# A change to a kernel

A Trainium2 kernel in raw Bass. Each change is traced through the code before it is run; then its result is given, and at the end why.

## The inputs

From the reference program:

~~~python
D_MODEL = 1024
BATCH = 1
SEQ = 1024
DEPTH = 2
GRID_W = 64
CTX_LEN = 256
CONV_WIDTH = 512
CONV_K = 3
N_HEADS = 8
N_KV_HEADS = 2
GROUP = N_HEADS // N_KV_HEADS
HEAD_DIM = 64
ATTN_WIDTH = N_HEADS * HEAD_DIM
KV_WIDTH = N_KV_HEADS * HEAD_DIM
WINDOW = 128
BLOCK = 128
ROPE_THETA = 10000.0
ROPE_FREQS = HEAD_DIM // 4
EPS = 1e-6
NEG = -1e30
IN_COLS = 4 * CONV_WIDTH + 2 * ATTN_WIDTH + 2 * KV_WIDTH + 2 * D_MODEL
kernel_name = "hybrid_conv_swa_dit_block"
_drawn_inputs = setup_inputs
def setup_inputs(seed: int = 0) -> dict:
    key = jax.random.key(seed)
    ks = jax.random.split(key, 14)
    nrm = jax.random.normal
    f32 = jnp.float32
    return {
        "x": nrm(ks[0], (BATCH, SEQ, D_MODEL), f32),
        "c": nrm(ks[1], (BATCH, D_MODEL), f32),
        "ctx": nrm(ks[2], (BATCH, CTX_LEN, D_MODEL), f32),
        "c_ctx": nrm(ks[3], (D_MODEL,), f32),
        "norm_w": 1.0 + 0.02 * nrm(ks[4], (DEPTH, D_MODEL), f32),
        "w_mod": nrm(ks[5], (DEPTH, D_MODEL, 3 * D_MODEL), f32) * (0.5 * D_MODEL ** -0.5),
        "b_mod": 0.01 * nrm(ks[6], (DEPTH, 3 * D_MODEL), f32),
        "w_in": nrm(ks[7], (DEPTH, D_MODEL, IN_COLS), f32) * D_MODEL ** -0.5,
        "conv_w": nrm(ks[8], (DEPTH, CONV_K, CONV_WIDTH), f32) * CONV_K ** -0.5,
        "w_a_out": nrm(ks[9], (DEPTH, CONV_WIDTH, D_MODEL), f32) * CONV_WIDTH ** -0.5,
        "w_b_out": nrm(ks[10], (DEPTH, ATTN_WIDTH, D_MODEL), f32) * ATTN_WIDTH ** -0.5,
        "attn_sink": 0.5 * nrm(ks[11], (DEPTH, N_HEADS), f32),
        "w_o": nrm(ks[12], (DEPTH, D_MODEL, D_MODEL), f32) * D_MODEL ** -0.5,
        "final_norm_w": 1.0 + 0.02 * nrm(ks[13], (D_MODEL,), f32),
    }
def setup_inputs(seed=0):
    import zlib
    import numpy as np
    out = dict(_drawn_inputs(seed))
    spreads = {}
    factors = {'ctx': 5.613, 'norm_w': 7.302, 'b_mod': 6.476, 'attn_sink': 8.0, 'final_norm_w': 2.742}
    for name, (base, spread) in spreads.items():
        noise = np.random.default_rng([zlib.crc32(name.encode()), seed]).standard_normal(out[name].shape)
        drawn = base * np.exp(spread * noise) if base else spread * noise
        out[name] = __import__('jax').numpy.asarray(drawn.astype(out[name].dtype))
    for name, factor in factors.items():
        out[name] = (out[name] * factor).astype(out[name].dtype)
    return out
~~~

## The kernel

This version passes the check below. Parts that the changes do not touch are left out, as marked.

~~~python
import concourse.bass as bass
import numpy as np
from concourse import mybir
from contextlib import ExitStack
F32 = mybir.dt.float32
F32R = mybir.dt.float32r
BF16 = mybir.dt.bfloat16
ACT = mybir.ActivationFunctionType
ALU = mybir.AluOpType
AX = mybir.AxisListType
D, SEQ, CTX, DEPTH, GRID_W = 1024, 1024, 256, 2, 64
CONV, CONV_K, HEADS, KV_HEADS, HD = 512, 3, 8, 2, 64
ATT, BLK, EPS, NEG = HEADS * HD, 128, 1e-6, -1e30
SCALE = HD ** -0.5
P = 128
KT = D // P
CT = CONV // P
PAIRS = HEADS // 2
# ... lines 19 to 31 left out
SHIFT_SCALE = 2 * D // MG
class Stream:
    def __init__(self, name, tokens, key0):
        self.name, self.T, self.key0 = name, tokens, key0
        self.chunks = [(o, min(CH, tokens - o)) for o in range(0, tokens, CH)]
        self.nch = len(self.chunks)
# ... lines 38 to 47 left out
LAT = Stream("lat", SEQ, 0)
CTXS = Stream("ctx", CTX, SEQ)
SIDE_TILES = 3
LEAD, FIRST = 4, 10
def fills(st):
    todo = [(t, c, k) for t in range(SIDE_TILES) for c in range(st.nch) for k in range(KT)]
    first = LEAD + FIRST
    out = [(todo[LEAD:first], [], [], todo[:LEAD])]
    at = first
    for b in range(1, st.blocks + 1):
        n = first + (len(todo) - first) * b // st.blocks - at
# ... lines 59 to 61 left out
        out.append((part[:a1], part[a1:a1 + a2], part[a1 + a2:], []))
# ... lines 63 to 70 left out
BODY = {"kv": [1, 1], "attn": [1] * 4, "mixb": [2, 2], "conv": [1] * 4, "mixa": [1, 1, 2] * 2,
        "wout": [1, 1]}
START = {"att_done": 1, "mod_part": 1, "exp_done": 1, "m_done": 1, "pt_copied": 1, "pt_done": 2, "qk_done": 1,
         "tap_done": 1, "slot_read": 1, "av_done": 1, "gb_out": 16}
class Phase:
    def __init__(self, kind, st, layer, base, tile0, slot0, round0, av0):
        self.kind, self.st, self.layer, self.base = kind, st, layer, base
        self.tile0, self.slot0, self.round0, self.av0 = tile0, slot0, round0, av0
def mod_groups(ph):
    if ph.kind != "conv" or ph.layer > 0:
        return 0, 0, 0
    first, layer = (0, 1) if ph.st is LAT else (SHIFT_SCALE, 0)
    return (MODS * P // MG - first) // CT, first, layer
# ... lines 84 to 102 stand in the diff
    for kind, st, layer in order:
        out.append(Phase(kind, st, layer, dict(count), tile, slot, rnd, av))
        n = st.nch if st else 0
        tiles = slots = rounds = avs = 0
        gain = {}
        if kind == "mod":
            gain = {"mod_done": 1}
            if layer == 0:
                gain.update({"row_ready": SHIFT_SCALE, "row_copied": SHIFT_SCALE,
# ... lines 112 to 120 stand in the diff
                    gain["x_spilled"] = 16
        elif kind == "kv":
            tiles, slots, rounds = 2, 2 * n, n
            gain = {"stack_hi": n, "stack_lo": n}
        elif kind == "attn":
            tiles, slots = 4 * PAIRS, 4 * PAIRS * n
            rounds = avs = PAIRS * st.round_of(st.blocks)
            nb = PAIRS * st.blocks
            gain = {"stack_hi": PAIRS * n, "stack_lo": PAIRS * n, "vcur_ready": PAIRS,
                    "qk_done": nb, "max_ready": nb, "negm_ready": nb, "sinkin_ready": nb,
                    "exp_done": 2 * nb, "den_ready": 2 * nb, "rden_ready": 2 * nb,
                    "p_ready": 2 * nb, "att_half": nb, "att_done": nb,
                    "gate_tanh": PAIRS * n, "yb_done": PAIRS}
        elif kind == "mixb":
            tiles, slots = KT // 2, KT * n
            gain = {"y_hi": CT, "y_lo": CT}
        elif kind == "conv":
            tiles, slots = 4 * CT, 4 * CT * n
            gain = {"halo_zero": 1, "gate_tanh": CT * n, "tap_done": 4 * CT,
                    "y_hi": CT * n, "y_lo": CT * n}
            groups = CT * mod_groups(out[-1])[0]
            gain.update({"wmt_in": 16 * groups, "row_ready": groups, "row_copied": groups})
            if groups:
                gain.update({"row_turned": CT, "mod_part": CT})
# ... lines 145 to 153 stand in the diff
                gain["out_scaled"] = KT * n
        if kind in ("load", "wout"):
            gain.update({"acc_zero": 1, "sq_ready": KT * n, "sq_added": KT * n})
        if kind in ("kv", "attn") and st.lat:
            r = n if kind == "kv" else PAIRS * n
            gain.update({"rope_shuf": r, "rope_sin": r, "rope_cos": r, "rope_out": r})
        gain["w_hi"] = gain["w_lo"] = tiles
        gain["mm_done"] = slots
        gain["pt_done"] = gain["pt_hi"] = gain["pt_copied"] = rounds
        for k, v in gain.items():
            count[k] = count.get(k, 0) + v
        tile, slot, rnd, av = tile + tiles, slot + slots, rnd + rounds, av + avs
    return out, tile, sorted(count)
def hybrid_block(nc, x, c, ctx, c_ctx, norm_w, w_mod, b_mod, w_in, conv_w, w_a_out, w_b_out,
                 attn_sink, w_o, final_norm_w, cos_t, sin_t, out):
    phases, n_tiles, counters = make_phases()
    stack = ExitStack()
    with stack:
        def sb(name, shape, dt=F32):
            return stack.enter_context(nc.sbuf_tensor(name, shape, dt))
        def zone(*sets):
            made = {}
            for n, tensors in enumerate(sets):
# ... lines 177 to 247 left out
        vec_rows, head_start, sq, hn, x_rows = (
            z4[n] for n in ("vec_rows", "head_start", "sq", "hn", "x_rows"))
        tgb, tga, gm, cu, yv, th = (z4[n] for n in ("tgb", "tga", "gm", "cu", "yv", "th"))
        v_cur, rraw, rsh, rout = (z4[n] for n in ("v_cur", "rraw", "rsh", "rout"))
        szb, gst = z4["szb"], z4["gst"]
        vraw = gst[:, 0]
        acc = {"lat": z4["acc_lat"], "ctx": acc_ctx}
# ... lines 255 to 266 left out
        sem = {n: new_sem(n) for n in counters}
# ... lines 268 to 277 left out
        w_in_v, w_a_v, w_b_v, w_o_v, w_mod_v = (
            w.rearrange("l (k p) n -> l p k n", p=P) for w in (w_in, w_a_out, w_b_out, w_o, w_mod))
        def count(i, per, first):
            if type(i) is int:
                return max(i * per + first, 0)
            assert first > 0
            return i * per + first
        def at(name, ph, more=0, i=0, per=0):
            return count(i, per, ph.base.get(name, 0) + more)
        def slots_at(ph, s, i=0, per=0):
            return count(i, per, ph.slot0 + s + 1)
        def bank(ph, s):
            return (ph.slot0 + s) % 2
        def reads_at(ph, s, i=0, per=0):
# ... lines 292 to 297 stand in the diff
            r = ph.st.round_of(ph.st.blocks)
            assert r % 2 == 0 and ph.av0 % 2 == 0 and ph.slot0 % 2 == 0 and ph.tile0 % 2 == 0
            return r
        def x_made(ph):
            made = next(p for p in phases if (p.kind, p.st, p.layer) == ("wout", LAT, ph.layer - 1))
            return (made.slot0 + KT * made.st.nch) // 2 + START["slot_read"]
        def s_of(ph):
            return 0 if ph.st.lat else 1
        def by_pair(eng, turn):
            with eng.Fori(0, KV_HEADS) as g:
# ... lines 308 to 310 left out
        def _(sp):
            def load_tile(ph, j, src, i=0, per=0):
                n = ph.tile0 + j
                sp.wait_ge(sem["w_lo"], count(i, per, n - 1))
                dst = raw[:, n % 2, :].rearrange("p (k n) -> p k n", k=src.shape[1])
                sp.dma_start(dst, src).then_inc(raw_in[n % 2], 16)
# ... lines 317 to 320 left out
            def cols(w, layer, col, n=P):
                if type(col) is not int:
                    place(col, 1)
                return w[layer][:, :, bass.ds(col, n)]
# ... lines 325 to 334 left out
            sp.dma_start(cos_s[:], cos_t).then_inc(tab_in, 16)
            sp.dma_start(sin_s[:], sin_t).then_inc(tab_in, 16)
            for ph in phases:
                L, st = ph.layer, ph.st
                if ph.kind == "mod":
                    for g in range(SHIFT_SCALE if L == 0 else 0):
                        sp.wait_ge(sem["row_ready"], at("row_ready", ph, g - 3))
                        sp.dma_start(wm[:, g % 4], w_mod_v[L][:, :, g * MG:(g + 1) * MG])\
                            .then_inc(wm_in[g % 4], 16)
                elif ph.kind == "load":
# ... lines 345 to 358 stand in the diff
                        sp.wait_ge(sem["xt_copied"], at("xt_copied", ph))
                        if L:
                            for b in range(2):
                                sp.wait_ge(slot_read[b], x_made(ph))
                        sp.dma_start(x_keep, xs[:]).then_inc(sem["x_spilled"], 16)
                elif ph.kind == "attn":
                    with sp.Fori(0, PAIRS) as i:
                        load_tile(ph, 0, cols(w_in_v, L, i * P + C_Q), i, 4)
                        load_tile(ph, 1, cols(w_in_v, L, i * P + C_ZB), i, 4)
                        load_tile(ph, 2, cols(w_in_v, L, i * (2 * P) + C_GB), i, 4)
                        load_tile(ph, 3, cols(w_in_v, L, i * (2 * P) + (C_GB + P)), i, 4)
                elif ph.kind == "mixb":
                    for t in range(2):
                        load_tile(ph, t, cols(w_b_v, L, 2 * t * P, 2 * P))
# ... lines 373 to 375 left out
                    for d in range(KT):
# ... lines 377 to 380 left out
                        if d in (1, 2):
                            load_tile(ph, d + 1, cols(w_b_v, L, 2 * (d + 1) * P, 2 * P))
                elif ph.kind == "conv":
                    G, g0, ML = mod_groups(ph)
                    with sp.Fori(0, CT) as i:
                        for j, col in enumerate((C_C, C_U, C_Z, C_B)):
                            load_tile(ph, j, cols(w_in_v, L, i * P + col), i, 4)
                            q = j - 1
                            if not 0 <= q < G:
                                continue
                            src = cols(w_mod_v, ML, i * (G * MG) + (g0 + q) * MG, MG)
# ... lines 392 to 396 left out
                elif ph.kind == "mixa":
                    with sp.Fori(0, 2) as i:
                        for h in range(2):
                            for e in range(2):
                                load_tile(ph, 3 * h + e,
                                          cols(w_in_v, L, i * (4 * P) + (C_GA + (2 * h + e) * P)),
                                          i, 6)
                            load_tile(ph, 3 * h + 2,
                                      cols(w_a_v, L, i * (4 * P) + 2 * h * P, 2 * P), i, 6)
                elif ph.kind == "wout":
                    for j in range(KT):
                        if st.lat or j >= 2:
                            load_tile(ph, j, cols(w_o_v, L, j * P))
# ... lines 410 to 418 left out
                elif ph.kind == "final":
# ... lines 420 to 427 left out
        def _(pool):
# ... lines 429 to 435 left out
            for at_, (s, v) in enumerate(started):
# ... lines 437 to 452 left out
            def rope_sin(ph, n, i=0, per=0):
                off, w = ph.st.chunks[n]
# ... lines 455 to 460 left out
            for ph in phases:
                L, st, n = ph.layer, ph.st, ph.st.nch if ph.st else 0
                if ph.kind == "norm":
                    for r, (c_, k) in enumerate((c_, k) for c_ in range(n) for k in range(KT)):
                        off, w = st.chunks[c_]
                        if r % 3 == 2:
                            continue
# ... lines 468 to 471 left out
                elif ph.kind == "load" or not st or not st.lat:
                    continue
                elif ph.kind == "kv":
# ... lines 475 to 478 left out
                elif ph.kind == "attn":
                    def pool_pair(i, g, ph=ph, st=st, n=n):
# ... lines 481 to 484 left out
                        for b, parts in enumerate(fills(st)):
# ... lines 486 to 489 left out
                elif ph.kind in ("mixb", "conv", "mixa", "wout"):
                    turns, per = {"mixb": (2, 2), "conv": (CT, 4), "mixa": (2, 6),
                                  "wout": (KT // 2, 2)}[ph.kind]
# ... lines 493 to 498 left out
        def _(act):
# ... lines 500 to 507 left out
            def square(ph, r, k, c_, i=0, per=0):
                st = ph.st
                off, w = st.chunks[c_]
# ... lines 511 to 516 left out
            first_kv = next(p for p in phases if p.kind == "kv")
            for ph in phases:
                L, st, n = ph.layer, ph.st, ph.st.nch if ph.st else 0
                if ph.kind == "mod":
                    for g in range(SHIFT_SCALE if L == 0 else 0):
                        act.wait_ge(sem["row_ready"], at("row_ready", ph, g + 1))
                        act.wait_ge(sem["row_turned"], at("row_turned", ph, g - 1))
                        act.activation(mrow0[:, g % 2], pS[0:2, (g % 2) * CH:(g % 2) * CH + MG],
                                       ACT.Copy).then_inc(sem["row_copied"], 1)
                    if L == 0:
                        high_part(first_kv, -2)
                        high_part(first_kv, -1)
                elif ph.kind == "load":
                    for c_ in range(n):
                        blocks = min(st.blocks, (c_ + 1) * CH // P)
# ... lines 532 to 538 stand in the diff
                        act.activation(acc[st.name][:, off:off + w], pS[:, c_ * CH:c_ * CH + w],
# ... lines 540 to 545 stand in the diff
                        act.wait_ge(sem["hn_ready"], at("hn_ready", ph, r + 1))
                        h = hn[:, r % 4, 0:w]
                        act.activation(h, h, ACT.Identity,
                                       bias=modv[:, L, k, s_of(ph):s_of(ph) + 1])\
                            .then_inc(sem["hf_ready"], 1)
                        act.wait_ge(sem["hf_ready"], at("hf_ready", ph, r + 1))
                        act.activation(hH[:, k, off:off + w], h, ACT.Copy)\
                            .then_inc(sem["hh_ready"], 1)
                elif ph.kind == "final":
                    act.preload_act_table(ACT.Sqrt)
                    for c_ in range(n):
                        rows = slice(c_ * CH // P, (c_ + 1) * CH // P)
                        act.wait_ge(sem["sum_done"], at("sum_done", ph, c_ + 1))
                        act.activation(rstd[:, rows], pS[:, c_ * CH:c_ * CH + CH // P], ACT.Sqrt,
                                       bias=eps[:, 0:1], scale=1.0 / D)\
                            .then_inc(sem["rms_ready"], 1)
                    for b in range(SEQ // P):
                        act.wait_ge(sem["rstd_ready"], at("rstd_ready", ph, b * P // CH + 1))
# ... lines 564 to 567 left out
                elif ph.kind == "kv":
                    def v_high(c_, ph=ph, st=st):
                        off, w = st.chunks[c_]
# ... lines 571 to 576 left out
                    for c_, (off, w) in enumerate(st.chunks):
                        act.wait_ge(sem["mm_done"], slots_at(ph, c_))
                        act.wait_ge(sem["hl_pool"], at("hl_pool", ph))
                        act.wait_ge(sem["hl_dve"], at("hl_dve", ph))
# ... lines 581 to 586 left out
                    for c_, (off, w) in enumerate(st.chunks):
                        s = n + c_
                        act.wait_ge(sem["mm_done"], slots_at(ph, s))
                        free = "rope_out" if st.lat else "stack_lo"
# ... lines 591 to 600 left out
                        cols = slice(st.key0 + off, st.key0 + off + w)
                        for g in range(KV_HEADS):
                            for half in (0, HD):
                                last = act.activation(kH[half:half + HD, g, cols],
                                                      r[g * HD:(g + 1) * HD, 0:w], ACT.Copy)
                        last.then_inc(sem["stack_hi"], 1)
                elif ph.kind == "attn":
                    nb, R, steps = st.blocks, av_turn(ph), fills(st)
                    act.wait_ge(sem["x_spilled"], at("x_spilled", ph))
                    def act_pair(i, g, ph=ph, st=st, n=n, nb=nb, R=R, steps=steps):
                        def take_q(c_):
                            off, w = st.chunks[c_]
                            act.wait_ge(sem["mm_done"], slots_at(ph, c_, i, 4 * n))
                            free = "rope_out" if st.lat else "stack_lo"
# ... lines 615 to 617 left out
                        def stack_q(c_):
                            off, w = st.chunks[c_]
# ... lines 620 to 636 left out
                        def side_slot(t, c_):
                            off, w = st.chunks[c_]
# ... lines 639 to 670 left out
                        for b, parts in enumerate(steps):
# ... lines 672 to 700 left out
                elif ph.kind == "mixb":
# ... lines 702 to 708 left out
                elif ph.kind == "conv":
# ... lines 710 to 718 left out
                    with act.Fori(0, CT) as i:
                        for c_, (off, w) in enumerate(st.chunks):
# ... lines 721 to 727 left out
                        for c_, (off, w) in enumerate(st.chunks):
# ... lines 729 to 738 left out
                        for c_, (off, w) in enumerate(st.chunks):
# ... lines 740 to 744 left out
                elif ph.kind == "mixa":
                    act.wait_ge(sem["y_lo"], at("y_lo", ph))
                    with act.Fori(0, 2) as i:
                        for h in range(2):
                            for e in range(2):
                                for c_, (off, w) in enumerate(st.chunks):
                                    s = (4 * h + e) * n + c_
                                    act.wait_ge(sem["mm_done"], slots_at(ph, s, i, 8 * n))
                                    act.wait_ge(sem["m_done"],
                                                at("m_done", ph, 2 * h * n, i, 4 * n))
                                    act.activation(tga[:, e, off:off + w], pp[:, bank(ph, s), 0:w],
                                                   ACT.Tanh, scale=0.5)\
# ... lines 757 to 768 stand in the diff
                                act.wait_ge(slot_read[bank(ph, j * n + c_)],
                                            reads_at(ph, j * n + c_, i, 2 * n))
                                square(ph, j * n + c_, i * 2 + j, c_, i, 2 * n)
                            if more:
                                high_part(ph, j, i)
                    if ph.tile0 + KT == n_tiles:
                        with act.Fori(0, KT // 2 - 1) as i:
                            wout_turn(i)
                        wout_turn(KT // 2 - 1, more=False)
                    else:
# ... lines 779 to 781 left out
        def _(dve):
            def rope(ph, n, s, i=0, turn=0, slots=0):
                off, w = ph.st.chunks[n]
                dve.wait_ge(sem["stack_lo"], at("stack_lo", ph, n, i, turn))
                dve.wait_ge(slot_read[bank(ph, s)], reads_at(ph, s, i, slots))
# ... lines 787 to 794 left out
            def low_part(ph, j, i=0, per=0):
                if ph.st is CTXS:
# ... lines 797 to 802 left out
            def add_square(ph, r, c_, i=0, per=0):
                off, w = ph.st.chunks[c_]
                a = acc[ph.st.name][:, off:off + w]
# ... lines 806 to 820 left out
            for ph in phases:
                L, st, n = ph.layer, ph.st, ph.st.nch if ph.st else 0
                s_ = s_of(ph) if st else 0
                if ph.kind == "mod":
                    if L == 0:
                        dve.wait_ge(sem["row_turned"], at("row_turned", ph, SHIFT_SCALE))
                        for s in range(2):
                            last = dve.scalar_tensor_tensor(
                                out=modv[:, L, 0:2 * KT, s],
# ... lines 830 to 835 left out
                    for s in range(2):
                        last = dve.scalar_tensor_tensor(
                            out=mod_a[:, :, s], in0=modv[:, L, KT:2 * KT, s], scalar=1.0,
                            in1=vec[:, V_NW + L * KT:V_NW + (L + 1) * KT],
# ... lines 840 to 842 left out
                elif ph.kind == "load":
# ... lines 844 to 846 left out
                    dve.memset(acc[st.name][:, 0:st.T], 0.0).then_inc(sem["acc_zero"], 1)
                    for b in range(st.blocks):
                        for h in range(2):
                            dve.wait_ge(sem["xt_mm"], at("xt_mm", ph, 2 * b + h + 1))
                            dve.tensor_copy(x_st[st.name][:, 4 * h:4 * h + 4, b * P:(b + 1) * P],
                                            pT[:, (ph.round0 + h) % 2, :]
                                            .rearrange("p (k t) -> p k t", k=4))\
                                .then_inc(sem["xt_copied"], 1)
                        c_ = b * P // CH
                        if b == min(st.blocks, (c_ + 1) * CH // P) - 1:
# ... lines 857 to 862 stand in the diff
                        off, w = ph.st.chunks[r // KT]
                        h = hH[:, r % KT, off:off + w].bitcast(F32)
# ... lines 865 to 875 stand in the diff
                                dve.wait_ge(sem[name], at(name, ph, done))
                            dve.scalar_tensor_tensor(
                                out=hn[:, r % 4, 0:w], in0=src[:, k, off:off + w],
                                scalar=mod_a[:, k, s_:s_ + 1], in1=rms[:, off:off + w],
                                op0=ALU.mult, op1=ALU.mult).then_inc(sem["hn_ready"], 1)
                            if r % 3 == 0 and r:
                                h_low(r - 1)
                elif ph.kind == "final":
                    for c_ in range(n):
                        rows = slice(c_ * CH // P, (c_ + 1) * CH // P)
                        dve.wait_ge(sem["rms_ready"], at("rms_ready", ph, c_ + 1))
                        dve.reciprocal(rstd[:, rows], rstd[:, rows]).then_inc(sem["rstd_ready"], 1)
                    for b in range(SEQ // P):
                        dve.wait_ge(sem["rstd_ready"], at("rstd_ready", ph, b * P // CH + 1))
# ... lines 890 to 893 left out
                elif ph.kind == "kv":
                    low_part(ph, 0)
                    for c_, (off, w) in enumerate(st.chunks):
# ... lines 897 to 904 left out
                    for c_, (off, w) in enumerate(st.chunks):
# ... lines 906 to 909 left out
                        cols = slice(st.key0 + off, st.key0 + off + w)
                        dve.wait_ge(sem["stack_hi"], at("stack_hi", ph, c_ + 1))
                        for g in range(KV_HEADS):
                            own = slice(g * HD, (g + 1) * HD)
                            for half in (0, HD):
                                last = dve.tensor_tensor(kL[half:half + HD, g, cols], r[own, 0:w],
                                                         kH[own, g, cols].bitcast(F32), ALU.subtract)
                        last.then_inc(sem["stack_lo"], 1)
                elif ph.kind == "attn":
                    nb, R, steps = st.blocks, av_turn(ph), fills(st)
                    def dve_pair(i, g, ph=ph, L=L, st=st, n=n, nb=nb, R=R, steps=steps):
# ... lines 921 to 926 left out
                        def q_chunk(c_):
                            off, w = st.chunks[c_]
# ... lines 929 to 935 left out
                            dve.tensor_tensor(q_st[0:HD, 1, off:off + w], r[HD:P, 0:w],
                                              q_st[HD:P, 1, off:off + w].bitcast(F32), ALU.subtract)\
                                .then_inc(sem["stack_lo"], 1)
# ... lines 939 to 950 left out
                        def gate_z(c_):
                            off, w = st.chunks[c_]
# ... lines 953 to 969 left out
                        for b, parts in enumerate(steps):
                            rounds = len(st.rounds(b - 1)) if b else 0
                            par = b % 2
                            if b < nb:
                                W = len(st.key_tiles(b)) * BLK
                                heads = bass.ds(i * 2 + L * HEADS, 2)
# ... lines 976 to 991 left out
                            if b < nb:
                                for h in range(2):
# ... lines 994 to 1000 left out
                                    dve.reciprocal(rden[one], rsum[one])\
# ... lines 1002 to 1027 left out
                elif ph.kind == "mixb":
# ... lines 1029 to 1033 left out
                    loads = before(ph, "mixb", lambda p: 4)
                    with dve.Fori(0, 2) as i:
                        for d in range(4):
                            dve.wait_ge(gb_in[d % 2], count(i, 32, 16 * (loads + d // 2 + 1)))
                            for c_, (off, w) in enumerate(st.chunks):
# ... lines 1039 to 1047 left out
                elif ph.kind == "conv":
# ... lines 1049 to 1055 left out
                    with dve.Fori(0, CT) as i:
                        low_part(ph, 0, i, 4)
                        for c_, (off, w) in enumerate(st.chunks):
# ... lines 1059 to 1068 left out
                        for tap in range(CONV_K):
                            wt = vec[:, bass.ds(i + (V_CW + (L * CONV_K + tap) * CT), 1)]
# ... lines 1071 to 1079 left out
                        for c_, (off, w) in enumerate(st.chunks):
# ... lines 1081 to 1094 left out
                        for c_, (off, w) in enumerate(st.chunks):
# ... lines 1096 to 1117 left out
                elif ph.kind == "mixa":
                    with dve.Fori(0, 2) as i:
                        for h in range(2):
                            for e in range(2):
                                low_part(ph, 3 * h + e, i, 6)
                            for e in range(2):
                                for c_, (off, w) in enumerate(st.chunks):
# ... lines 1125 to 1127 left out
                                                reads_at(ph, s - 2 * n, i, 8 * n))
                                    dve.wait_ge(sem["mm_done"], slots_at(ph, s, i, 8 * n))
                                    dve.scalar_tensor_tensor(
                                        out=gm[:, q % 2, 0:w], in0=tga[:, e, off:off + w],
                                        scalar=1.0, in1=pp[:, bank(ph, s), 0:w],
                                        op0=ALU.add, op1=ALU.mult)\
                                        .then_inc(slot_read[bank(ph, s)], 1)
                                    dve.wait_ge(slot_read[bank(ph, s)], reads_at(ph, s, i, 8 * n))
                                    md = m[st.name][:, i * 4 + (2 * h + e), off:off + w]
                                    dve.tensor_tensor(md, md, gm[:, q % 2, 0:w], ALU.add)\
# ... lines 1138 to 1150 stand in the diff
                    gates = modv[:, L].rearrange("p t s -> p (t s)")
                    with dve.Fori(0, KT // 2) as i:
                        for j in range(2):
                            for c_, (off, w) in enumerate(st.chunks):
                                s = j * n + c_
                                dve.wait_ge(sem["mm_done"], slots_at(ph, s, i, 2 * n))
                                if st.lat and j == 0 and c_ == 0:
                                    dve.wait_ge(sem["x_in"], at("x_in", ph, 16, i, 16))
                                xe = x_st[st.name][:, i * 2 + j, off:off + w]
                                dve.scalar_tensor_tensor(
# ... lines 1161 to 1165 left out
                                if L == DEPTH - 1:
# ... lines 1167 to 1170 left out
        def _(pe):
            def k_step(ph, j, s, c_, k, kts, a_hi, a_lo, e=0):
                off, w = ph.st.chunks[c_]
                wb = (ph.tile0 + j) % 2
                col = (k * (KT // kts) + e) * P
                o = pp[:, bank(ph, s), 0:w]
                hi, lo = wH[:, wb, col:col + P], wL[:, wb, col:col + P]
                ah, al = a_hi[:, k, off:off + w], a_lo[:, k, off:off + w]
                pe.matmul(o, hi, ah, start=(k == 0), stop=False)
                pe.matmul(o, hi, al, start=False, stop=False)
                return pe.matmul(o, lo, ah, start=False, stop=(k == kts - 1))
            def open_slot(ph, s, i=0, per=0):
# ... lines 1183 to 1189 stand in the diff
                    for c_ in range(n):
                        s = s0 + e * n + c_
# ... lines 1192 to 1198 stand in the diff
            def score_pieces(st, b, h):
                tiles = st.key_tiles(b)
                pieces, masks = [], []
                for t, kb in enumerate(tiles):
                    col = (h * len(tiles) + t) * BLK
                    if pieces and col % CH and pieces[-1][1] + pieces[-1][2] == kb * BLK:
                        pieces[-1][2] += BLK
                    else:
                        pieces.append([col, kb * BLK, BLK])
                    if st.lat and kb < st.blocks and kb != b:
                        masks.append((col, mask_prev if kb < b else mask_next))
                return pieces, masks
            pe.wait_ge(const_ready, 10)
            pe.wait_ge(vec_in, 16 * 6)
            pe.transpose(pO[:, 0:V_ALL], vec_rows[:], ident[0:V_ALL, 0:V_ALL]).then_inc(vec_mm, 1)
            pe.wait_ge(silu_ready, 1)
            for ph in phases:
                L, st, n = ph.layer, ph.st, ph.st.nch if ph.st else 0
                if ph.kind == "mod":
                    def turn_row(g, ph=ph):
                        pe.wait_ge(sem["row_copied"], at("row_copied", ph, g + 1))
                        for h in range(2):
                            last = pe.matmul(pO[:, 4 * g + 2 * h:4 * g + 2 * h + 2],
# ... lines 1222 to 1227 stand in the diff
                        for k in range(KT):
                            last = pe.matmul(pS[0:2, (g % 2) * CH:(g % 2) * CH + MG],
                                             silu_c[:, 2 * k:2 * k + 2], wm[:, g % 4, k, :],
                                             start=(k == 0), stop=(k == KT - 1))
                        last.then_inc(sem["row_ready"], 1)
                        if g:
                            turn_row(g - 1)
                    if L == 0:
                        turn_row(SHIFT_SCALE - 1)
                elif ph.kind == "load":
                    earlier = before(ph, "load", lambda p: p.st.blocks // 2)
                    pe.wait_ge(sem["pt_copied"], at("pt_copied", ph))
                    for b in range(st.blocks):
                        pe.wait_ge(xr_in[b % 2], 16 * (earlier + b // 2 + 1))
                        for h in range(2):
                            pe.wait_ge(sem["xt_copied"], at("xt_copied", ph, 2 * b + h - 1))
                            for k in range(4):
                                last = pe.transpose(
# ... lines 1246 to 1252 stand in the diff
                    pe.wait_ge(sem["rms_ready"], at("rms_ready", ph))
# ... lines 1254 to 1260 stand in the diff
                                      start=True, stop=True).then_inc(sem["sum_done"], 1)
                    else:
                        for c_ in range(n):
                            for t in range(CH // P):
                                tok = c_ * CH + t * P
                                last = pe.matmul(pS[:, c_ * CH + t:c_ * CH + t + 1],
                                                 acc[st.name][:, tok:tok + P], ones[:, 0:1],
                                                 start=True, stop=True)
                            last.then_inc(sem["sum_done"], 1)
                        pe.wait_ge(sem["pt_copied"], at("pt_copied", ph))
# ... lines 1271 to 1279 left out
                elif ph.kind == "kv":
                    for j in range(2):
                        open_tile(ph, j)
                        for c_ in range(n):
                            s = j * n + c_
                            open_slot(ph, s)
                            for k in range(KT):
                                if j == 0:
                                    done, total = lows(c_ * KT + k + 1), lows(n * KT)
                                    for x, name in enumerate(("hl_pool", "hl_dve")):
# ... lines 1290 to 1292 left out
                            if j == 1:
                                pe.wait_ge(slot_read[bank(ph, c_)], reads_at(ph, c_))
                                pe.wait_ge(sem["pt_copied"], at("pt_copied", ph, c_ - 1))
                                for t in range(ph.st.chunks[c_][1] // P):
# ... lines 1297 to 1300 left out
                elif ph.kind == "attn":
                    nb, R, steps = st.blocks, av_turn(ph), fills(st)
                    def pe_pair(i, g, ph=ph, st=st, n=n, nb=nb, R=R, steps=steps):
                        project(ph, 0, 0, hH, hL, i=i, tiles=4, slots=4 * n)
# ... lines 1305 to 1314 left out
                        def scores(b):
                            pe.wait_ge(sem["stack_lo"], at("stack_lo", ph, b * BLK // CH + 1, i, n))
                            pe.wait_ge(sem["exp_done"], at("exp_done", ph, 2 * b, i, 2 * nb))
                            for h in range(2):
                                q = q_st[:, h, b * BLK:(b + 1) * BLK]
                                pieces, masks = score_pieces(st, b, h)
                                for col, key, keys in pieces:
# ... lines 1322 to 1326 left out
                                    for x in inside:
                                        last = pe.matmul(pS[:, x[0]:x[0] + BLK], ident_b[:], x[1][:],
                                                         start=False, stop=x is inside[-1])
# ... lines 1330 to 1341 left out
                        def times_v(b, r):
# ... lines 1343 to 1347 left out
                            for t, kb in enumerate(st.rounds(b)[r]):
                                cols = slice(2 * t * BLK, 2 * (t + 1) * BLK)
                                end = r == len(st.rounds(b)) - 1 and t == len(st.rounds(b)[r]) - 1
                                pe.matmul(o, v_cur[:, kb, :], ptH[:, rr % 2, cols],
                                          start=(r == 0 and t == 0), stop=False)
                                last = pe.matmul(o, v_cur[:, kb, :],
                                                 ptL[:, rr % 2, cols], start=False, stop=end)
                            last.then_inc(av_done[rr % 2], 1)
                        for b, parts in enumerate(steps):
# ... lines 1357 to 1377 left out
                elif ph.kind == "mixb":
                    with pe.Fori(0, 2) as i:
                        for j in range(2):
                            project(ph, j, 2 * j * n, yH, yL, kts=CT, outs=2, i=i, tiles=2,
                                    slots=4 * n, ready="y_lo")
                elif ph.kind == "conv":
# ... lines 1384 to 1387 left out
                    with pe.Fori(0, CT) as i:
                        for j in range(4):
                            project(ph, j, j * n, hH, hL, i=i, tiles=4, slots=4 * n)
# ... lines 1391 to 1408 left out
                elif ph.kind == "mixa":
                    pe.wait_ge(sem["y_lo"], at("y_lo", ph))
                    with pe.Fori(0, 2) as i:
                        for h in range(2):
                            for e in range(2):
                                project(ph, 3 * h + e, (4 * h + e) * n, hH, hL, i=i, tiles=6,
                                        slots=8 * n)
                            project(ph, 3 * h + 2, (4 * h + 2) * n, yH, yL, kts=CT, outs=2, i=i,
                                    tiles=6, slots=8 * n)
                elif ph.kind == "wout":
# ... lines 1419 to 1425 stand in the diff
    inv_freq = (10000.0 ** (-np.arange(freqs, dtype=np.float32) / freqs)).astype(np.float32)
    place = np.where((p // 32) % 2 == 0, t // GRID_W, t % GRID_W).astype(np.float32)
    ang = place * inv_freq[p % freqs]
    sign = np.where((p // freqs) % 2 == 0, -1.0, 1.0).astype(np.float32)
    return np.cos(ang).astype(np.float32), (np.sin(ang) * sign).astype(np.float32)
_INS = ["x", "c", "ctx", "c_ctx", "norm_w", "w_mod", "b_mod", "w_in", "conv_w", "w_a_out",
        "w_b_out", "attn_sink", "w_o", "final_norm_w"]
def kernel(**inputs):
    import concourse.bacc as bacc
    from concourse.bass_utils import run_bass_kernel_spmd as run
# ... lines 1436 to 1445 left out
~~~

## The check

Each version is built for the chip and then run in the instruction-level simulator with its race detector on. The run must end, and the outputs must be finite and agree with the reference within bounds. A version can fail by a data race, a semaphore race, a deadlock, NaN or inf, wrong values, a read of memory that it has not written, or a refusal by the build. The simulator fills memory that was never written with NaN and refuses most reads of bytes that still belong to an earlier tile. The race detector takes semaphore waits and drains, with what follows from them, as order. Queue order serves between TensorE's matmuls and transposes, except in the row-tile case below; on another engine it does not order a compute instruction's write after an earlier compute instruction's read, whatever the distance. It also counts as data races, when nothing orders them, two engines on one PSUM bank and 32-partition quadrant, reads included; two matmuls from different row tiles of one tiling mode into one bank and quadrant; and two Pool instructions in which different Q7 cores both read or both write the same 16 partitions, the cores being counted from each operand's start partition. A wait on an engine's compute instruction covers its earlier compute instructions. Most reads of SBUF or PSUM bytes last written under another tensor's name are refused, padding included.

## Change 1, to the kernel above

~~~diff
--- before.py
+++ after.py
@@ -84,19 +84,22 @@
 def lows(r):
     return r - r // 3, r // 3
 def make_phases():
-    order = []
+    order = [("load", CTXS, 0), ("stat", CTXS, 0), ("mod", None, 0)]
     for layer in range(DEPTH):
-        if layer == 0:
-            order.append(("load", CTXS, layer))
-        order.append(("mod", None, layer))
         last = layer == DEPTH - 1
         for st in (CTXS, LAT):
-            order += [("norm", st, layer), ("kv", st, layer)]
-            if st is LAT or not last:
-                order += [(k, st, layer) for k in ("attn", "mixb", "conv", "mixa")]
-                if layer == 0 and st is CTXS:
-                    order.append(("load", LAT, layer))
-                order.append(("wout", st, layer))
+            order.append(("norm", st, layer))
+            if last and st is CTXS:
+                order.append(("stat", LAT, layer))
+            order.append(("kv", st, layer))
+            if last and st is CTXS:
+                continue
+            order += [(k, st, layer) for k in ("attn", "mixb", "conv", "mixa", "msplit")]
+            if not last and st is CTXS:
+                order += [("load", LAT, layer), ("stat", LAT, layer)]
+            elif not last:
+                order += [("mod", None, layer + 1), ("stat", CTXS, layer + 1)]
+            order.append(("wout", st, layer))
     order.append(("final", LAT, DEPTH))
     count, out = {k: v for k, v in START.items() if k not in ("slot_read", "av_done", "gb_out")}, []
     tile = slot = rnd = av = 0
@@ -112,9 +115,13 @@
                              "row_turned": SHIFT_SCALE, "modv_ready": 1})
         elif kind == "load":
             gain = {"xt_mm": 2 * st.blocks, "xt_copied": 2 * st.blocks}
+        elif kind == "stat":
+            gain = {"sum_done": n, "rms_ready": n, "rstd_ready": n}
         elif kind in ("norm", "final"):
-            gain = {"sum_done": n, "rms_ready": n, "rstd_ready": n}
-            if kind == "norm":
+            gain = {}
+            if kind == "final":
+                gain = {"sum_done": n, "rms_ready": n, "rstd_ready": n}
+            else:
                 gain.update({"hn_ready": KT * n, "hf_ready": KT * n, "hh_ready": KT * n, "hl_pool": lows(KT * n)[0],
                              "hl_dve": lows(KT * n)[1]})
                 if st.lat:
@@ -145,9 +152,10 @@
         elif kind == "mixa":
             tiles, slots = KT + KT // 2, 2 * KT * n
             gain = {"m_done": KT * n}
+        elif kind == "msplit":
+            gain = {"mh_ready": KT, "ml_ready": KT}
         elif kind == "wout":
             tiles, slots = KT, KT * n
-            gain = {"mh_ready": KT, "ml_ready": KT}
             if st.lat:
                 gain["x_in"] = 16 * X_PARTS
             if layer == DEPTH - 1:
@@ -292,6 +300,8 @@
             return count(i, per // 2, (ph.slot0 + s) // 2 + 1 + START["slot_read"])
         def before(ph, kind, of):
             return sum(of(p) for p in phases[:phases.index(ph)] if p.kind == kind)
+        def after(ph, kind, st):
+            return next(p for p in phases[phases.index(ph):] if (p.kind, p.st) == (kind, st))
         def gb_used(ph):
             return before(ph, "attn", lambda p: PAIRS * p.st.nch)
         def av_turn(ph):
@@ -345,14 +355,14 @@
                     src = (x[0] if st.lat else ctx[0]).rearrange("(b p) n -> b p n", p=P)
                     if st.lat:
                         for j in range(2):
-                            load_tile(phases[phases.index(ph) + 1], j, cols(w_o_v, L, j * P))
+                            load_tile(after(ph, "wout", CTXS), j, cols(w_o_v, L, j * P))
                     sp.wait_ge(vec_mm, 1)
                     sp.wait_ge(sem["m_done"], at("m_done", ph))
                     for b in range(st.blocks):
                         sp.wait_ge(sem["xt_mm"], at("xt_mm", ph, 2 * (b - 1)))
                         sp.dma_start(x_rows[:, b % 2], src[b]).then_inc(xr_in[b % 2], 16)
                 elif ph.kind == "norm":
-                    kv = phases[phases.index(ph) + 1]
+                    kv = after(ph, "kv", st)
                     load_tile(kv, 0, cols(w_in_v, L, C_V))
                     load_tile(kv, 1, cols(w_in_v, L, C_K))
                     if st.lat:
@@ -532,7 +542,7 @@
                         act.wait_ge(sem["xt_copied"], at("xt_copied", ph, 2 * blocks))
                         for k in range(KT):
                             square(ph, c_ * KT + k, k, c_)
-                elif ph.kind == "norm":
+                elif ph.kind == "stat":
                     act.preload_act_table(ACT.Sqrt)
                     for c_, (off, w) in enumerate(st.chunks):
                         act.wait_ge(sem["sum_done"], at("sum_done", ph, c_ + 1))
@@ -540,6 +550,7 @@
                                        ACT.Sqrt, bias=eps[:, 0:1], scale=1.0 / D)\
                             .then_inc(sem["rms_ready"], 1)
                     act.preload_act_table(ACT.Exp)
+                elif ph.kind == "norm":
                     act.wait_ge(sem["mm_done"], slots_at(ph, -1))
                     for r, (c_, k) in enumerate((c_, k) for c_ in range(n) for k in range(KT)):
                         off, w = st.chunks[c_]
@@ -757,12 +768,13 @@
                                         .then_inc(slot_read[bank(ph, s)], 1)
                                 high_part(ph, 3 * h + e, i)
                             high_part(ph, 3 * h + 2, i)
-                elif ph.kind == "wout":
+                elif ph.kind == "msplit":
                     act.wait_ge(sem["m_done"], at("m_done", ph))
                     act.wait_ge(sem["mm_done"], slots_at(ph, -1))
                     for k in range(KT):
                         act.activation(hH[:, k, 0:st.T], m[st.name][:, k, :], ACT.Copy, scale=0.25)\
                             .then_inc(sem["mh_ready"], 1)
+                elif ph.kind == "wout":
                     def wout_turn(i, more=True, ph=ph, n=n):
                         for j in range(2):
                             for c_ in range(n):
@@ -857,6 +869,12 @@
                             dve.wait_ge(sem["acc_zero"], at("acc_zero", ph, 1))
                             for k in range(KT):
                                 add_square(ph, c_ * KT + k, c_)
+                elif ph.kind == "stat":
+                    rms = acc[st.name]
+                    for c_, (off, w) in enumerate(st.chunks):
+                        dve.wait_ge(sem["rms_ready"], at("rms_ready", ph, c_ + 1))
+                        dve.reciprocal(rms[:, off:off + w], rms[:, off:off + w])\
+                            .then_inc(sem["rstd_ready"], 1)
                 elif ph.kind == "norm":
                     src, rms = x_st[st.name], acc[st.name]
                     def h_low(r, ph=ph):
@@ -865,11 +883,9 @@
                         dve.wait_ge(sem["hh_ready"], at("hh_ready", ph, r + 1))
                         dve.tensor_tensor(hL[:, r % KT, off:off + w], hn[:, r % 4, 0:w], h,
                                           ALU.subtract).then_inc(sem["hl_dve"], 1)
+                    dve.wait_ge(sem["stack_lo"], at("stack_lo", ph))
+                    dve.wait_ge(sem["rstd_ready"], at("rstd_ready", ph))
                     for c_, (off, w) in enumerate(st.chunks):
-                        dve.wait_ge(sem["rms_ready"], at("rms_ready", ph, c_ + 1))
-                        dve.reciprocal(rms[:, off:off + w], rms[:, off:off + w])\
-                            .then_inc(sem["rstd_ready"], 1)
-                        dve.wait_ge(sem["rstd_ready"], at("rstd_ready", ph, c_ + 1))
                         for k in range(KT):
                             r = c_ * KT + k
                             for name, done in zip(("hl_pool", "hl_dve"), lows(max(0, r - 3))):
@@ -1138,13 +1154,14 @@
                                         .then_inc(sem["m_done"], 1)
                                     dve.wait_ge(sem["m_done"], at("m_done", ph, q + 1, i, 4 * n))
                             low_part(ph, 3 * h + 2, i, 6)
-                elif ph.kind == "wout":
+                elif ph.kind == "msplit":
                     for k in range(KT):
                         dve.wait_ge(sem["mh_ready"], at("mh_ready", ph, k + 1))
                         dve.scalar_tensor_tensor(
                             out=hL[:, k, 0:st.T], in0=m[st.name][:, k, :], scalar=0.25,
                             in1=hH[:, k, 0:st.T].bitcast(F32), op0=ALU.mult, op1=ALU.subtract)\
                             .then_inc(sem["ml_ready"], 1)
+                elif ph.kind == "wout":
                     dve.memset(acc[st.name][:, 0:st.T], 0.0).then_inc(sem["acc_zero"], 1)
                     dve.wait_ge(sem["acc_zero"], at("acc_zero", ph, 1))
                     dve.wait_ge(sem["mod_part"], at("mod_part", ph))
@@ -1183,7 +1200,8 @@
                 pe.wait_ge(slot_read[bank(ph, s - 2)], reads_at(ph, s - 2, i, per))
             def open_tile(ph, j, i=0, per=0):
                 pe.wait_ge(sem["w_lo"], count(i, per, ph.tile0 + j + 1))
-            def project(ph, j, s0, a_hi, a_lo, kts=KT, outs=1, i=0, tiles=0, slots=0, ready=None):
+            def project(ph, j, s0, a_hi, a_lo, kts=KT, outs=1, i=0, tiles=0, slots=0, ready=None,
+                        first=0):
                 open_tile(ph, j, i, tiles)
                 n = ph.st.nch
                 for e in range(outs):
@@ -1192,7 +1210,7 @@
                         open_slot(ph, s, i, slots)
                         for k in range(kts):
                             if ready and e == 0 and c_ == 0:
-                                pe.wait_ge(sem[ready], at(ready, ph, k + 1))
+                                pe.wait_ge(sem[ready], at(ready, ph, first + k + 1))
                             last = k_step(ph, j, s, c_, k, kts, a_hi, a_lo, e)
                             if k == kts - 1:
                                 last.then_inc(sem["mm_done"], 1)
@@ -1222,6 +1240,7 @@
                                              mrow0[:, g % 2, h * P:(h + 1) * P],
                                              ident[0:2, 0:2], start=True, stop=True)
                         last.then_inc(sem["row_turned"], 1)
+                    pe.wait_ge(sem["rms_ready"], at("rms_ready", ph))
                     for g in range(SHIFT_SCALE if L == 0 else 0):
                         pe.wait_ge(wm_in[g % 4], 16 * (g // 4 + 1))
                         pe.wait_ge(sem["row_copied"], at("row_copied", ph, g - 1))
@@ -1246,7 +1265,7 @@
                                     pT[:, (ph.round0 + h) % 2, k * P:(k + 1) * P],
                                     x_rows[:, b % 2, (4 * h + k) * P:(4 * h + k + 1) * P], ident[:])
                             last.then_inc(sem["xt_mm"], 1)
-                elif ph.kind in ("norm", "final"):
+                elif ph.kind in ("stat", "final"):
                     pe.wait_ge(sem["exp_done"], at("exp_done", ph))
                     pe.wait_ge(sem["row_copied"], at("row_copied", ph))
                     pe.wait_ge(sem["mod_part"], at("mod_part", ph))
@@ -1254,7 +1273,7 @@
                     made = next(p for p in reversed(phases[:phases.index(ph)])
                                 if p.kind in ("load", "wout") and p.st is st)
                     pe.wait_ge(sem["sq_added"], at("sq_added", made, KT * n))
-                    if ph.kind == "norm":
+                    if ph.kind == "stat":
                         for c_, (off, w) in enumerate(st.chunks):
                             pe.matmul(pS[:, c_ * CH:c_ * CH + w], ones[:],
                                       acc[st.name][:, off:off + w],
@@ -1419,7 +1438,7 @@
                     with pe.Fori(0, KT // 2) as i:
                         for j in range(2):
                             project(ph, j, j * n, hH, hL, i=i, tiles=2, slots=2 * n,
-                                    ready="ml_ready")
+                                    ready="ml_ready", first=-KT)
 def rope_tables():
     freqs = HD // 4
     p, t = np.arange(P)[:, None], np.arange(SEQ)[None, :]
~~~

### Trace

**Step 1. Hunks in order.**
- `make_phases`: new order, with new kinds `stat` and `msplit`.
- Gains: `sum_done`, `rms_ready` and `rstd_ready` move to `stat`; `mh_ready` and `ml_ready` move to `msplit`.
- `after()` is a phase lookup. SP uses it for the early wout tiles and the kv tiles.
- ACT: Sqrt from `pS` into `acc` moves to `stat`; the `hH` split moves to `msplit`.
- DVE: the reciprocal on `acc` moves to `stat`; norm gains waits on `stack_lo` and `rstd_ready`; the `hL` split moves to `msplit`.
- PE: `project` gains `first`; mod waits `rms_ready`; the sums run in `stat`; wout passes `first=-KT`.

**Step 2. The order by hand.**
- Opening: load C0, stat C0, mod 0.
- Layer 0 context: norm C0, kv, attn, mixb, conv, mixa, msplit, load L0, stat L0, wout C0.
- Layer 0 latent: norm L0, kv, attn, mixb, conv, mixa, msplit, mod 1, stat C1, wout L0.
- Layer 1: norm C1, stat L1, kv C1, norm L1, kv through msplit, wout L1, final.

Each norm has one earlier stat for its stream and layer. `made` resolves to load C0, load L0, wout C0 and wout L0 for the four stats, so each sum reads the newest `acc`.

**Step 3. Lookups and counts.** `after(ph, "wout", CTXS)` from load L0 gives wout C0, past stat L0. `after(ph, "kv", st)` from norm C1 skips stat L1 and gives kv C1. `stat` and `msplit` add no tiles, slots or rounds, so the even-value assertion in `av_turn` keeps its numbers.

For wout, `at("ml_ready", ph, first + k + 1)` has a base that already holds msplit's 8. With `first=-8`, k=0 asks base-7, k=3 base-4 and k=7 base: exactly msplit's first, fourth and last increments. wout L0 has base 16 and asks 9 to 16. No later msplit intervenes.

**Step 4. `pS` in stat C0 followed by mod 0.** Could mod's row matmul hit bank 0 while ACT takes the square root? PE now executes `pe.wait_ge(sem["rms_ready"], at("rms_ready", ph))`, whose base at mod 0 is 1, stat C0's single chunk. That covers the ACT read. stat C0 itself waits `exp_done` 1 and `mod_part` 1, both START values, and `row_copied` 0, so it does not wait on a later mod.

**Step 5. `pS` at the other stats.**
- stat L0 waits `row_copied`, including mod 0 and conv C0, and `exp_done` from attn C0.
- Its chunks go to separate CH-wide banks, so ACT on chunk 0 does not meet PE on chunk 1.
- stat C1 waits conv L0's rows and attn L0's exps.
- stat L1 waits `rms_ready` through stat C1.
- The next scores come after a norm: DVE waits `rstd_ready`, and PE waits the `hl_*` counters in kv. The chain reaches the last ACT read.

**Step 6. Can the engines wait in a ring around load L0?** SP issues wout C0's two tiles before its `m_done` wait, so ACT's lookahead `high_part` in mixa is fed as before. ACT msplit needs `m_done` and finished matmuls. PE then transposes, DVE copies, ACT squares and DVE adds; PE sums on `sq_added`; ACT posts `rms_ready`; DVE posts `rstd_ready`. All engines take msplit, load, stat and wout in the same order, and no arrow points backwards. For stat L1, PE needs only wout L0's `sq_added`; ACT and DVE finish norm C1 first, which does not need PE's stat. SP in mod 1 does nothing.

**Step 7. mod 1 before wout L0.** Does DVE read `modv[:, 1]` too soon? conv L0 writes it on DVE, up to `mod_part`. Previously wout's `mod_part` wait lay between. Now mixa's `dve.wait_ge(sem["m_done"], at("m_done", ph, q + 1, i, 4 * n))` waits on later DVE instructions and so covers the writes. mod 1 overwrites `mod_a`; norm L0's reads were all finished by the same waits, and norm C1 is the next reader. The gates wout L0 reads are in `modv[:, 0]`, which mod 1 leaves alone.

**Step 8. `mod_a` into norm.** The Vector page of the Trainium skill warns that its drain does not make a same-engine read after write safe, so a wait is needed. For norm C1, `rstd_ready` is posted by stat C1 after mod 1 on DVE and covers it. For norm C0, stat C0 comes before mod 0, so its `rstd_ready` no longer covers mod 0, and `stack_lo` has base 0. The order depends on a wait at the end of mod. The gain `mod_done` is 1 per mod, but the closing lines of that branch are left out. The printed lines neither close this nor show a fault.

**Step 9. `x_st` and `acc` into norm.** load L0's DVE copies into `x_st` precede stat L0's reciprocal, so `rstd_ready` covers them. wout L0's writes precede stat L1's likewise. ACT overwrites `acc` after `sum_done`, which covers PE's reads; DVE inverts after `rms_ready`. `acc_ctx` already had to survive the latent phases, and `acc_lat` had to survive norm C1 and kv C1, as sums; the bytes are now read and rewritten in place earlier. wout L0's memset follows msplit's `mh_ready` waits on DVE, so mixa's ACT use of the zone is finished.

**Step 10. `hn` at norm L1, after kv C1.** Formerly the `rms_ready` wait covered kv C1 on PE and ACT, because the sums followed it. Now stat L1 precedes kv C1. `dve.wait_ge(sem["stack_lo"], at("stack_lo", ph))` covers DVE's reads of the key buffer and, through `stack_hi`, ACT's. The PE transposes come after the key matmul and `stack_hi` need not cover them. The `pt_hi` and `pt_copied` gains point to a consumer after `pt_done`, but the DVE lines that would wait there are left out, as is the zone layout that says whether the value buffer shares `hn`'s bytes. No conflict is shown.

**Step 11. Remaining `hH` and `hL` order.** ACT norm keeps `act.wait_ge(sem["mm_done"], slots_at(ph, -1))`, and msplit has the same line with slot0 at mixa's end. `hL` writers follow `hh_ready` or `mh_ready`. PE reads through `ml_ready`, which implies `mh_ready`. Sqrt is preloaded and Exp restored inside each stat, and msplit uses Copy.

**Step 12. Weighing.** No fault is certain. The open places are mod 0's final wait (step 8), kv C1's transposes against `hn` (step 10), and any unprinted wout wait counted from the moved `mh_ready` or `ml_ready`. The first two would be data races and the third a hang. The riskiest new access is norm L1's first write of `hn`, closed for DVE and ACT by the added `stack_lo` wait. The forecast is a pass.

Verdict before the run: it passes the check (chance of passing: 77 in 100).

### Result

The version passed the check.

## Why change 1 passed

A near version failed with a data race:

~~~text
RaceCondition: Single-core race (core 0)
WRITE(hn) without proper synchronization with prior op READ(rraw) which is DVE instruction #1044, but this WRITE is only synchronized with DVE instructions through #1040.
Prior Instruction I-5402 : DVE TensorTensor out=[dt.float32r@kL_set+164864:[[2560, 64], [1, 256]]] in=[dt.float32@rraw_set:[[512, 64], [1, 256]], dt.float32@kH_set+1024:[[2560, 64], [1, 256]]] op=AluOpType.subtract 
[cut]
~~~

From that version to this one:

~~~diff
--- before.py
+++ after.py
@@ -884,4 +884,5 @@
                         dve.tensor_tensor(hL[:, r % KT, off:off + w], hn[:, r % 4, 0:w], h,
                                           ALU.subtract).then_inc(sem["hl_dve"], 1)
+                    dve.wait_ge(sem["stack_lo"], at("stack_lo", ph))
                     dve.wait_ge(sem["rstd_ready"], at("rstd_ready", ph))
                     for c_, (off, w) in enumerate(st.chunks):
~~~

The easiest place to break was norm L1's first write of `hn`. norm L1 follows kv C1 directly, as it did before, but the new order puts ("stat", LAT, 1) before kv C1. In the kernel before the change, `dve.reciprocal` ran inside norm L1, after kv C1's subtracts on DVE. The wait on `rstd_ready` that followed it covered those subtracts, because a wait on an engine's compute instruction covers its earlier compute instructions. The reciprocal is now in stat L1, ahead of kv C1, so `rstd_ready` says nothing about them.

The added `dve.wait_ge(sem["stack_lo"], at("stack_lo", ph))` restores the order. Its base includes kv C1's increment, which `last.then_inc(sem["stack_lo"], 1)` puts on the last subtract.

The near version differs only by that line. Its message names a `READ(rraw)` by a DVE subtract at `kH_set+1024` with 256 columns, which is the context kv. The `hn` write was synchronized only through #1040, and the read is #1044. The message does not print the layer, but only kv C1 fits the printed order: kv C0's subtracts precede stat L0's reciprocal on DVE, so `rstd_ready` covers them at norm L0.

The deciding rule is the check's: queue order on DVE does not order a write after an earlier read. The Vector page states only that its drain does not make a same-engine read after write safe.

On a chip. No chip run of this version is shown, and a pass in the simulator leaves that open.

The trace in hindsight. Step 10 decided it: it saw that stat L1 now precedes kv C1 and closed DVE's reads of the key buffer with `stack_lo`. It named only the lost `rms_ready` cover; for DVE's own reads the lost cover was the reciprocal's `rstd_ready`. Steps 8 and 10 left mod 0's closing wait, the value transposes and the zone layout to left-out lines, and step 12 added unprinted wout waits. The pass settles these for the simulator only; it shows neither a race nor a hang in them.

To carry over. When a self-waited instruction is moved ahead of another phase on the same engine, list which earlier reads its semaphore used to cover, and check that a wait still covers them before their shared bytes are overwritten.
